# A change to a kernel

A Trainium2 kernel in raw Bass. Each change is traced through the code before it is run; then its result is given, and at the end why.

## The inputs

From the reference program:

~~~python
D_MODEL = 1024
BATCH = 1
SEQ = 1024
DEPTH = 1
DEC_BATCH = 8
DEC_SEQ = 1
PAST_LEN = 4096
PAGE_SIZE = 128
HEAD_DIM = 64
D_ATTN = D_MODEL // 2
N_HEADS = D_ATTN // HEAD_DIM
D_CONV = D_MODEL - D_ATTN
CONV_WIDTH = 3
WIN_KEYS = 128
DILATIONS = (1, 4, 16)
MAX_WINDOW = WIN_KEYS * max(DILATIONS)
N_GROUPS = 4
EXPERTS_PER_GROUP = 8
N_EXPERTS = N_GROUPS * EXPERTS_PER_GROUP
TOP_K = 2
D_EXPERT = D_MODEL // 2
MOE_BLOCK = 128
EPS = 1e-6
NEG = -1e30
kernel_name = 'hymba_dilated_shortconv_hmoe_step'
_drawn_inputs = setup_inputs
def setup_inputs(seed: int = 0) -> dict:
    key = jax.random.key(seed)
    ks = jax.random.split(key, 20)
    w_buf = min(MAX_WINDOW, PAST_LEN)
    def nrm(k, shape, scale):
        return jax.random.normal(k, shape, jnp.float32) * scale
    def gain(k, shape):
        return 1.0 + 0.01 * jax.random.normal(k, shape, jnp.float32)
    return {
        'x_prompt': nrm(ks[0], (BATCH, SEQ, D_MODEL), 1.0),
        'x_sample': nrm(ks[1], (DEC_BATCH, DEC_SEQ, D_MODEL), 1.0),
        'cache_k': nrm(ks[2], (DEPTH, DEC_BATCH, w_buf, N_HEADS, HEAD_DIM), 1.0),
        'cache_v': nrm(ks[3], (DEPTH, DEC_BATCH, w_buf, N_HEADS, HEAD_DIM), 1.0),
        'state_conv': nrm(ks[4], (DEPTH, DEC_BATCH, CONV_WIDTH - 1, D_CONV), 1.0),
        'norm_mix': gain(ks[5], (DEPTH, D_MODEL)),
        'w_in': nrm(ks[6], (DEPTH, D_MODEL, 3 * D_ATTN + 3 * D_CONV), D_MODEL ** -0.5),
        'conv_w': nrm(ks[7], (DEPTH, CONV_WIDTH, D_CONV), CONV_WIDTH ** -0.5),
        'norm_out_attn': gain(ks[8], (DEPTH, D_ATTN)),
        'norm_out_conv': gain(ks[9], (DEPTH, D_CONV)),
        'w_out': nrm(ks[10], (DEPTH, D_MODEL, D_MODEL), D_MODEL ** -0.5),
        'norm_ffn': gain(ks[11], (DEPTH, D_MODEL)),
        'w_router_group': nrm(ks[12], (DEPTH, D_MODEL, N_GROUPS), D_MODEL ** -0.5),
        'b_router_group': nrm(ks[13], (DEPTH, N_GROUPS), 0.01),
        'w_router_expert': nrm(ks[14], (DEPTH, D_MODEL, N_EXPERTS), D_MODEL ** -0.5),
        'b_router_expert': nrm(ks[15], (DEPTH, N_EXPERTS), 0.01),
        'w_gate': nrm(ks[16], (DEPTH, N_EXPERTS, D_MODEL, D_EXPERT), D_MODEL ** -0.5),
        'w_up': nrm(ks[17], (DEPTH, N_EXPERTS, D_MODEL, D_EXPERT), D_MODEL ** -0.5),
        'w_down': nrm(ks[18], (DEPTH, N_EXPERTS, D_EXPERT, D_MODEL), D_EXPERT ** -0.5),
        'norm_final': gain(ks[19], (D_MODEL,)),
    }
def setup_inputs(seed=0):
    import zlib
    import numpy as np
    out = dict(_drawn_inputs(seed))
    spreads = {}
    factors = {'norm_mix': 2.959,
     'norm_out_attn': 4.3,
     'norm_out_conv': 4.614,
     'norm_ffn': 3.223,
     'b_router_group': 8.0,
     'b_router_expert': 4.92,
     'norm_final': 5.648}
    for name, (base, spread) in spreads.items():
        noise = np.random.default_rng([zlib.crc32(name.encode()), seed]).standard_normal(out[name].shape)
        drawn = base * np.exp(spread * noise) if base else spread * noise
        out[name] = __import__('jax').numpy.asarray(drawn.astype(out[name].dtype))
    for name, factor in factors.items():
        out[name] = (out[name] * factor).astype(out[name].dtype)
    return out
~~~

## The kernel

This version passes the check below. Parts that the changes do not touch are left out, as marked.

~~~python
from contextlib import ExitStack
import numpy as np
import concourse.bass as bass
from concourse import mybir
F32 = mybir.dt.float32
F32R = mybir.dt.float32r
I32 = mybir.dt.int32
ALU = mybir.AluOpType
ACT = mybir.ActivationFunctionType
X = mybir.AxisListType.X
P = 128
D = 1024
KD = D // P
SEQ = 1024
NS = 8
NTOK = SEQ + NS
NT = SEQ // P + 1
NQ = SEQ // P
H = 8
DH = 64
DA = H * DH
MA = DA // P
# ... lines 23 to 37 left out
NEG = -1e30
# ... lines 39 to 41 left out
def constants():
# ... lines 43 to 49 left out
    dist = p + (SEQ - P) - np.arange(SEQ)[None, :]
    count = sum(((dist >= 0) & (dist % d == 0) & (dist <= d * WIN)).astype(np.int32) for d in DIL)
    amask = np.where(count > 0, np.log(np.maximum(count, 1)), NEG).astype(np.float32)
    smask = np.full((NS, NS, H), NEG, np.float32)
    smask[np.arange(NS), np.arange(NS)] = np.log(len(DIL))
    return const, amask, smask.reshape(NS, NS * H)
# ... lines 56 to 58 left out
def program(nc, a):
    with ExitStack() as ctx:
        def sb(name, shape, dt=F32):
            return ctx.enter_context(nc.sbuf_tensor(name, shape, dt))
        def sem(name):
            return ctx.enter_context(nc.semaphore(name))
        base = -(-nc.sbuf_base // 32) * 32
        def at(name, offset, shape, dt=F32):
            return nc.alloc_sbuf_tensor_at(name, [P] + list(shape), dt, offset=base + offset)[:]
        class Pack:
            def __init__(self, start, end):
                self.next, self.end = start, end
            def __call__(self, name, shape, dt=F32):
                t = at(name, self.next, shape, dt)
# ... lines 73 to 77 left out
        QT, CT, MISC, WOUT = 145408, 161920, 178432, 79872
        keep = Pack(0, XRES)
        cst = keep("cst", [4 * P + 2 * NT + 1])
        gout = keep("gout", [KD])
        cw = keep("cw", [MA, CONV])
        cstate = keep("cstate", [MA, 2, NS])
        uout = keep("uout", [MA, NS + 2])
        SROW = keep.next
        srow = keep("srow", [3, DA])[0:NS]
        stat = keep("stat", [96])
# ... lines 88 to 90 left out
        oexp = keep("oexp", [OVER + 1], I32)
        gi_s = keep("gi_s", [1], I32)[0:SLOTS]
        si_s = keep("si_s", [1], I32)[0:SLOTS]
        ident, ramp = cst[:, 0:P], cst[:, P:2 * P]
        before, ones = cst[:, 2 * P:3 * P], cst[:, 3 * P:4 * P]
        tokv = cst[:, 4 * P:4 * P + NT]
# ... lines 97 to 104 stand in the diff
        NXT, NXN = 4, 3
        pack = Pack(XRES, WEI)
        xt = [pack(f"x_tile{s}", [D]) for s in range(NXT)]
        xn = [pack(f"xn{s}", [D]) for s in range(NXN)]
        gmix = pack("gmix", [D])
        junk = pack("junk", [D])
        pack = Pack(XRES, WEI)
        kT = pack("kT", [MA, NTOK])
        v = pack("v", [NQ, DA])
        pack = Pack(WEI, QT)
        h_hi = pack("h_hi", [KD, NTOK], F32R)
        h_lo = pack("h_lo", [KD, NTOK], F32R)
        w_raw = [pack(f"w_raw{s}", [KD, P]) for s in range(3)]
        w_hi = [pack(f"w_hi{s}", [KD, P], F32R) for s in range(2)]
        w_lo = [pack(f"w_lo{s}", [KD, P], F32R) for s in range(2)]
        own = pack("own", [DA])[0:NS]
        own_sum = pack("own_sum", [H])[0:NS]
        qT = at("qT", QT, [MA, NTOK])
        cT = at("cT", CT, [MA, NTOK])
        kn = at("kn", CT, [NQ, DA])
        pack = Pack(MISC, END)
# ... lines 126 to 128 left out
        z = pack("z", [NTOK])
        vT = [pack("vT0", [NTOK]), at("vT1", cc_at, [NTOK])]
        kv = pack("kv", [2, len(DIL) * DA])
        sscore = pack("sscore", [len(DIL) + 1, NS * H])
        sprob = pack("sprob", [3 * P + NS])[0:64]
# ... lines 134 to 143 stand in the diff
        xres = at("xres", XRES, [NT, D])
        pack = Pack(WEI + 16384, WOUT)
        a_hi = [pack(f"a_hi{s}", [2 * MA, P], F32R) for s in range(2)]
        a_lo = [pack(f"a_lo{s}", [2 * MA, P], F32R) for s in range(2)]
        pack = Pack(MISC, END)
        sq = [pack(f"sq{s}", [2 * MA, P]) for s in range(2)]
        sqs = [pack(f"sq_sum{s}", [2, P]) for s in range(2)]
        h2 = [pack(f"h2_{s}", [D]) for s in range(2)]
        h2T = [pack(f"h2T{s}", [KD, P]) for s in range(2)]
        gffn = pack("gffn", [D])
        wr = pack("wr", [KD, NGRP + NE])
        rbias = pack("rbias", [NGRP + NE])
        lg = pack("lg", [NT, NGRP + NE])
        rt = Pack(MISC, TMP)
# ... lines 158 to 162 left out
        r_le, r_eq8, r_oh, r_le2 = (rt(f"rl{i}", [NT, EPG]) for i in range(4))
# ... lines 164 to 176 left out
        wg = [at(f"w_gate{s}", unit(u), [KD, DE]) for s, u in enumerate((0, 3))]
        wu = [at(f"w_up{s}", unit(u), [KD, DE]) for s, u in enumerate((1, 5))]
        wd = [at(f"w_down{s}", unit(u), [DE // P, D]) for s, u in enumerate((4, 6))]
        wg_lo = [at(f"w_gate_lo{s}", unit(u), [KD, DE], F32R) for s, u in enumerate((0, 3))]
        wu_lo = [at(f"w_up_lo{s}", unit(u), [KD, DE], F32R) for s, u in enumerate((1, 5))]
        wd_lo = [at(f"w_down_lo{s}", unit(u), [DE // P, D], F32R) for s, u in enumerate((4, 6))]
        wg_hi = at("w_gate_hi", unit(2), [KD, DE], F32R)
        wu_hi = at("w_up_hi", unit(7), [KD, DE], F32R)
        wd_hi = at("w_down_hi", unit(8), [DE // P, D], F32R)
        pack = Pack(TMP, END)
        xg = pack("x_rows", [D])[0:SLOTS]
        xT_hi = pack("xT_hi", [KD, SLOTS], F32R)
        xT_lo = pack("xT_lo", [KD, SLOTS], F32R)
        sg = pack("silu_gate", [DE])[0:SLOTS]
        ysb = pack("y_rows", [D])[0:SLOTS]
        pack = Pack(SROW, SROW + 12 * DA)
# ... lines 193 to 196 left out
        pack = Pack(WEI, QT)
        yt = [pack(f"y_tile{s}", [2, D]) for s in range(NY)]
        ot = [pack(f"out_tile{s}", [D]) for s in range(NO)]
        gfin = pack("gfin", [D])
        fjunk = pack("fjunk", [D])
        psum = ctx.enter_context(nc.psum_tensor("psum", [P, 8 * 512], F32))
        def bank(b, n=1):
            return psum[:, 512 * b:512 * (b + n)]
        h2_d = nc.dram_tensor("h2_rows", [NTOK, D], F32, kind="Internal").ap()
        y_d = nc.dram_tensor("y_rows", [2 * NTOK, D], F32, kind="Internal").ap()
# ... lines 207 to 239 left out
        spv_ready = sem("spv_ready")
        s_attn = sem("s_attn")
        s_ready = sem("s_ready")
        masked = sem("masked")
        exped = sem("exped")
# ... lines 245 to 254 stand in the diff
        a_ready = sem("a_ready")
        sq_ready = sem("sq_ready")
        sq_summed = sem("sq_summed")
        ssq_ready = sem("ssq_ready")
        std_ac_ready = sem("std_ac_ready")
# ... lines 260 to 279 left out
        class Flow:
            def __init__(self, tag):
                self.gate_in = [[sem(f"{tag}_gate_in{s}_{h}") for h in range(2)] for s in range(2)]
                self.up_in = [[sem(f"{tag}_up_in{s}_{h}") for h in range(2)] for s in range(2)]
                self.down_in = [[sem(f"{tag}_down_in{s}_{h}") for h in range(2)] for s in range(2)]
# ... lines 285 to 314 left out
        tiles = [("q", m) for m in range(MA)] + [("k", m) for m in range(MA)] + [("v", m) for m in range(MA)]
        for m in range(MA):
            tiles += [("c", m), ("u", m), ("b", m)]
        column = {"q": 0, "k": DA, "v": 2 * DA, "b": 3 * DA, "c": 3 * DA + 512, "u": 3 * DA + 1024}
# ... lines 319 to 322 left out
        for kind, m in tiles[1:]:
# ... lines 324 to 331 left out
            if (kind, m) == ("v", MA - 1):
                groups += [("kn", i, 0) for i in range(NQ)] + [("vn", MA - 1, j) for j in range(3)]
        number = {g: i for i, g in enumerate(groups)}
        taker = []
        taken = {"act": 0, "dve": 0}
        for i, g in enumerate(groups):
            e = "dve" if g[0] in "ubx" or (g[0] == "q" and i % 2) else "act"
            taken[e] += 1
            taker.append((e, taken[e]))
        def wait_emptied(eng, g):
            e, n = taker[g]
            eng.wait_ge(act_emptied if e == "act" else dve_emptied, n)
        def group_psum(g):
            return bank(g % 4)
        SCORE_AT = 5
        TURN_AT = SCORE_AT + NS
        VALUES_AT = len(tiles) - 6
# ... lines 349 to 364 stand in the diff
            def load_win(t):
                kind, m = tiles[t]
                c = column[kind] + m * P
                if t >= 3:
                    sp.wait_ge(w_ready, t - 2)
                sp.dma_start(w_raw[t % 3], a["w_in"][:, c:c + P].rearrange("(k p) n -> p k n", p=P)
                             ).then_inc(win_in[t % 3], 16)
            def load_x(t):
                if t >= NXT:
                    sp.wait_ge(xn_ready, t - NXT + 1)
                src = a["x_prompt"][t * P:(t + 1) * P, :] if t < NQ else a["x_sample"]
# ... lines 376 to 389 left out
            for t in range(3, len(tiles)):
                load_win(t)
                if tiles[t] == ("b", 1):
                    for m in range(MA):
# ... lines 394 to 397 left out
                    for i in range(NQ):
# ... lines 399 to 404 left out
            sp.dma_start(amask, a["amask"]).then_inc(mask_in, 16)
            sp.wait_ge(u_ready, MA)
# ... lines 407 to 410 left out
            for k in range(KD):
# ... lines 412 to 414 left out
            sp.dma_start(gffn, a["norm_ffn"].partition_broadcast(P)).then_inc(router_in, 16)
            sp.dma_start(wr, a["w_router"]).then_inc(router_in, 16)
            sp.dma_start(rbias, a["b_router"].partition_broadcast(P)).then_inc(router_in, 16)
            sp.wait_ge(v_out, 16)
            sp.wait_ge(pv_done, NSTEP)
# ... lines 420 to 426 stand in the diff
                for h in range(2):
                    sp.dma_start(half_of(wg[s], h), a["w_gate"][e * P:(e + 1) * P, h * HALF:(h + 1) * HALF]
                                 ).then_inc(f.gate_in[s][h], 16)
            def load_up(f, s, e):
                for h in range(2):
# ... lines 432 to 495 left out
        def _(pe):
            mm = nc.tensor.matmul
            pe.wait_ge(const_in, 16)
            def proj(g):
# ... lines 500 to 502 left out
                ps = group_psum(g)
# ... lines 504 to 541 left out
            def query_all_partitions(b):
# ... lines 543 to 546 left out
                mm(bank(4 + b % 2), ident[0:NS, b:b + 1].broadcast_to([NS, P]), srow[:, 0, :],
                   start=True, stop=True).then_inc(qb_ready, 1)
            def sample_scores_turned():
                pe.wait_ge(scored, NS + 1)
                ps = bank(6)[0:64, :]
                for r in range(3):
                    nc.tensor.transpose(ps[:, r * P:(r + 1) * P], sscore[:, r, :], ident)
                nc.tensor.transpose(ps[:, 3 * P:3 * P + NS], sscore[0:NS, 3, :], ident[0:NS, 0:NS]
                                    ).then_inc(sT_ready, 1)
            def sample_probs_turned():
                pe.wait_ge(sp_ready, 1)
                ps = bank(7)
                for r in range(3):
                    nc.tensor.transpose(ps[:, r * 64:(r + 1) * 64], sprob[:, r * P:(r + 1) * P], ident[0:64, 0:64])
                nc.tensor.transpose(ps[0:NS, 192:256], sprob[:, 3 * P:3 * P + NS], ident[0:64, 0:64]
                                    ).then_inc(spT_ready, 1)
            def sample_values(b):
                out = bank(4).rearrange("p (m c) -> p m c", m=8)
                if b == 0:
                    pe.wait_ge(spT_copied, 1)
                    for m in range(MA):
                        mm(out[:, m, :], srow[:, 2, m * P:(m + 1) * P], sprobT[0:NS, 3, :],
                           start=(m == 0), stop=False, skip_group_check=True)
                n = NS + b
                pe.wait_ge(kv_in[n % 2], 48 * (n // 2 + 1))
                for r in range(3):
                    for m in range(MA):
                        ins = mm(out[:, m, b * H:(b + 1) * H], kv[:, n % 2, r * DA + m * P:r * DA + (m + 1) * P],
                                 sprobT[:, r, b * H:(b + 1) * H], start=False, stop=(r == 2),
                                 skip_group_check=True)
# ... lines 577 to 580 left out
            for g, (kind, i, n) in enumerate(groups):
# ... lines 582 to 585 left out
                if SCORE_AT <= t < SCORE_AT + NS:
                    query_all_partitions(t - SCORE_AT)
                if t == TURN_AT:
                    sample_scores_turned()
                if t == TURN_AT + 4:
                    sample_probs_turned()
# ... lines 592 to 654 stand in the diff
                    pe.wait_ge(wo_ready, KD)
                pe.wait_ge(sq_summed, t + 1)
                if t:
                    pe.wait_ge(std_ac_ready, t)
                for c in range(2):
                    ins = mm(bank(6)[0:w, 2 * t + c:2 * t + c + 1], sqs[t % 2][:, c, 0:w], ones[:, 0:1],
# ... lines 661 to 663 left out
                for half in range(2):
                    for c in range(2):
                        g = 4 * t + 2 * half + c
                        if g >= 4:
                            pe.wait_ge(o_used, g - 3)
                        out = bank(2 * half + c)[0:w, :]
                        cols = slice(half * 512, (half + 1) * 512)
                        for m in range(c * MA, (c + 1) * MA):
                            first_m, last_m = m == c * MA, m == (c + 1) * MA - 1
                            hi, lo = a_hi[t % 2][:, m, :], a_lo[t % 2][:, m, :]
                            if w < P:
                                out = bank(2 * half + c)
                            mm(out, hi, wo_hi[:, m, cols], start=first_m, stop=False)
                            mm(out, lo, wo_hi[:, m, cols], start=False, stop=False)
                            ins = mm(out, hi, wo_lo[:, m, cols], start=False, stop=last_m)
                        ins.then_inc(o_ready, 1)
            def route(t):
# ... lines 681 to 684 left out
                for half in range(2):
                    if t >= 1:
                        pe.wait_ge(h2T_copied, 2 * t)
                    for c in range(4):
                        k = 4 * half + c
                        ins = nc.tensor.transpose(bank(4 + half)[:, c * w:(c + 1) * w],
                                                  h2[t % 2][0:w, k * P:(k + 1) * P], ident[0:w, 0:w])
# ... lines 692 to 696 left out
                for k in range(KD):
                    ins = mm(bank(7)[0:w, t * NR:(t + 1) * NR], h2T[t % 2][:, k, 0:w], wr[:, k, :],
                             start=(k == 0), stop=(k == KD - 1))
# ... lines 700 to 786 left out
        def unload_group(eng, copy, g):
            kind, i, n = groups[g]
            ps = group_psum(g)
# ... lines 790 to 803 left out
        def _(act):
            steps = [0]
            def step(ins):
                steps[0] += 1
                ins.then_inc(act_step, 1)
                act.wait_ge(act_step, steps[0])
            def square_sum(t):
                w = rows(t)
                act.wait_ge(x_in[t], 16)
                step(nc.scalar.activation(junk[0:w, :], xt[t % NXT][0:w, :], ACT.Square, accum_out=ssq_x[0:w, t:t + 1]))
                nc.scalar.activation(std_x[0:w, t:t + 1], ssq_x[0:w, t:t + 1], ACT.Sqrt, bias=eps[0:w, :],
                                     scale=1.0 / D).then_inc(std_ready, 1)
            def upper_weights(t):
# ... lines 817 to 820 left out
                nc.scalar.copy(w_hi[t % 2], w_raw[t % 3]).then_inc(w_hi_ready, 1)
# ... lines 822 to 825 left out
            for g, (kind, i, n) in enumerate(groups):
                if n == 0 and (kind, i) in tiles and tiles.index((kind, i)) + 1 < len(tiles):
                    upper_weights(tiles.index((kind, i)) + 1)
                if kind == "x":
                    w = rows(i)
                    act.wait_ge(group_done, g + 1)
                    nc.scalar.copy(h_hi[:, 4 * n:4 * n + 4, i * P:i * P + w],
# ... lines 833 to 836 left out
                if taker[g][0] == "act":
                    act.wait_ge(group_done, g + 1)
                    if kind == "q":
                        ins = nc.scalar.mul(qT[:, i, n * TC:(n + 1) * TC], group_psum(g)[:, 0:TC], DH ** -0.5)
                    elif kind == "c":
                        if i >= 1:
                            wait_emptied(act, number["u", i - 1, n])
                        else:
                            act.wait_ge(group_done, number["vn", MA - 1, 2] + 1)
                        ins = nc.scalar.copy(cc[:, n * TC:(n + 1) * TC], group_psum(g)[:, 0:TC])
                    else:
                        if kind == "v" and i >= 2:
                            act.wait_ge(group_done, number["vn", i - 2, 2] + 1)
                        ins = unload_group(act, nc.scalar.copy, g)
# ... lines 851 to 853 left out
                if tiles.index((kind, i)) == TURN_AT + 2:
                    act.wait_ge(smax_ready, 1)
                    nc.scalar.activation(sprob, bank(6)[0:64, 0:3 * P + NS], ACT.Exp, bias=sneg,
                                         accum_out=sl).then_inc(sexp_ready, 1)
                if tiles.index((kind, i)) == TURN_AT + 4:
                    act.wait_ge(spT_ready, 1)
                    nc.scalar.copy(sprobT[0:NS, 3, :], bank(7)[0:NS, 192:256])
# ... lines 861 to 904 stand in the diff
                cols = slice(t * P, t * P + w)
                nc.scalar.activation(sq[t % 2][:, 0:MA, 0:w], qT[:, :, cols], ACT.Square)
                nc.scalar.activation(sq[t % 2][:, MA:2 * MA, 0:w], cT[:, :, cols], ACT.Square).then_inc(sq_ready, 1)
                nc.scalar.copy(a_hi[t % 2][:, 0:MA, 0:w], qT[:, :, cols])
                nc.scalar.copy(a_hi[t % 2][:, MA:2 * MA, 0:w], cT[:, :, cols]).then_inc(a_hi_ready, 1)
            def roots(t):
# ... lines 911 to 914 left out
                nc.scalar.activation(std_ac[0:w, :], bank(6)[0:w, 2 * t:2 * t + 2], ACT.Sqrt, bias=eps[0:w, :],
                                     scale=1.0 / DA).then_inc(std_ac_ready, 1)
            def root_ffn(t):
# ... lines 918 to 923 left out
                step(nc.scalar.activation(h2[c][0:w, :], xres[0:w, t, :], ACT.Square, accum_out=ssq_f[0:w, c:c + 1]))
                nc.scalar.activation(std_f[0:w, c:c + 1], ssq_f[0:w, c:c + 1], ACT.Sqrt, bias=eps[0:w, :],
                                     scale=1.0 / D).then_inc(std_f_ready, 1)
            def copy_h2T(t):
                w = rows(t)
                for half in range(2):
                    act.wait_ge(h2T_ready, 2 * t + half + 1)
                    if t >= 2:
                        act.wait_ge(lg_ready, t - 1)
                    nc.scalar.copy(h2T[t % 2][:, 4 * half:4 * half + 4, 0:w],
                                   bank(4 + half)[:, 0:4 * w].rearrange("p (k t) -> p k t", k=4)
# ... lines 935 to 945 left out
            nc.scalar.activation(r_d, r_d, ACT.Exp).then_inc(gexp_ready, 1)
            act.wait_ge(vd_ready, 1)
            nc.scalar.activation(r_vd, r_vd, ACT.Exp).then_inc(vexp_ready, 1)
            def upper_rows(f, n):
                for half in range(2):
                    act.wait_ge(f.xT_ready, 2 * n + (half + 1))
                    nc.scalar.copy(xT_hi[:, 4 * half:4 * half + 4, :],
                                   bank(4 + half)[:, 0:4 * SLOTS].rearrange("p (k t) -> p k t", k=4)
                                   ).then_inc(f.xT_hi_done, 1)
            def upper_weight(dst, src, chunks, ready, landed, count):
                half = chunks // 2
                for c in range(2):
                    part = slice(c * half, (c + 1) * half)
                    act.wait_ge(landed[c], count)
                    nc.scalar.copy(dst[:, part, :], src[:, part, :]).then_inc(ready, 1)
# ... lines 961 to 969 left out
            def copy_y(f, n):
                act.wait_ge(f.y_done, n + 1)
                nc.scalar.copy(ysb, bank(2, 2)[0:SLOTS, :]).then_inc(f.y_out, 1)
# ... lines 973 to 1019 left out
            for t in range(NT):
# ... lines 1021 to 1026 left out
                nc.scalar.activation(std_f[0:w, c:c + 1], ssq_f[0:w, c:c + 1], ACT.Sqrt, bias=eps[0:w, :],
                                     scale=1.0 / D).then_inc(fin_std, 1)
        @block.vector
        def _(dve):
            vec = nc.vector
            steps = [0]
            def step(ins):
                steps[0] += 1
                ins.then_inc(dve_step, 1)
                dve.wait_ge(dve_step, steps[0])
            def normalise(t):
# ... lines 1038 to 1042 left out
                vec.scalar_tensor_tensor(out=xn[t % NXN][0:w, :], in0=xt[t % NXT][0:w, :], scalar=rst_x[0:w, t:t + 1],
                                         in1=gmix[0:w, :], op0=ALU.mult, op1=ALU.mult).then_inc(xn_ready, 1)
# ... lines 1045 to 1058 left out
            def own_scores():
# ... lines 1060 to 1062 left out
                vec.tensor_tensor(sscore[0:NS, 3, :].rearrange("p (b h) -> p b h", b=NS),
                                  ssm.rearrange("p (b h) -> p b h", b=NS),
                                  own_sum.unsqueeze(1).broadcast_to([NS, NS, H]), ALU.add).then_inc(scored, 1)
            def conv(m):
# ... lines 1067 to 1076 left out
                vec.tensor_copy(uout[:, m, :], u[:, SEQ:NTOK + 2]).then_inc(u_ready, 1)
# ... lines 1078 to 1082 left out
            for g, (kind, i, n) in enumerate(groups):
                if n == 0 and (kind, i) in tiles and tiles.index((kind, i)) + 1 < len(tiles):
                    lower_weights(tiles.index((kind, i)) + 1)
                if taker[g][0] == "dve":
                    dve.wait_ge(group_done, g + 1)
                    ps = group_psum(g)
                    if kind == "x":
# ... lines 1090 to 1092 left out
                        ins = vec.tensor_tensor(h_lo[:, 4 * n:4 * n + 4, there],
                                                ps[:, 0:4 * w].rearrange("p (k t) -> p k t", k=4),
                                                h_hi[:, 4 * n:4 * n + 4, there].bitcast(F32), ALU.subtract)
                    elif kind == "q":
                        ins = vec.tensor_scalar(qT[:, i, n * TC:(n + 1) * TC], ps[:, 0:TC], DH ** -0.5, None, ALU.mult)
                    elif kind == "u":
# ... lines 1099 to 1101 left out
                        ins = vec.tensor_tensor(u[:, 2 + n * TC:2 + (n + 1) * TC], ps[:, 0:TC],
                                                cc[:, n * TC:(n + 1) * TC], ALU.mult)
                    elif kind == "b":
                        if i == 0 and n == 0:
                            dve.wait_ge(kn_out, 16)
                        ins = vec.tensor_tensor(cT[:, i, n * TC:(n + 1) * TC], ps[:, 0:TC],
                                                z[:, n * TC:(n + 1) * TC], ALU.mult)
# ... lines 1109 to 1127 left out
                if t == TURN_AT + 1:
                    dve.wait_ge(sT_ready, 1)
                    step(vec.tensor_reduce(smx, bank(6)[0:64, 0:3 * P + NS], X, ALU.max))
                    vec.tensor_scalar(sneg, smx, -1.0, None, ALU.mult).then_inc(smax_ready, 1)
                if t == TURN_AT + 3:
                    dve.wait_ge(sexp_ready, 1)
                    step(vec.reciprocal(srl, sl))
                    vec.tensor_scalar(sprob, sprob, srl, None, ALU.mult).then_inc(sp_ready, 1)
            dve.wait_ge(spv_ready, 1)
            out = bank(4).rearrange("p (m b h) -> p m b h", m=8, b=NS)
            for m in range(MA):
                for e in range(2):
                    part = slice(e * DH, (e + 1) * DH)
# ... lines 1141 to 1187 stand in the diff
                w = rows(t)
                dve.wait_ge(sq_ready, t + 1)
                if t >= 2:
                    dve.wait_ge(ssq_ready, t - 1)
                vec.tensor_reduce(sqs[t % 2][:, :, 0:w],
                                  sq[t % 2][:, :, 0:w].rearrange("p (c m) t -> p c t m", c=2), X, ALU.add
                                  ).then_inc(sq_summed, 1)
                dve.wait_ge(a_hi_ready, t + 1)
                for c, src in enumerate((qT, cT)):
                    m = slice(c * MA, (c + 1) * MA)
# ... lines 1198 to 1200 left out
            def residual(t):
# ... lines 1202 to 1204 left out
                step(vec.reciprocal(rst_ac[0:w, :], std_ac[0:w, :]))
                for half in range(2):
                    x = xres[0:w, t, half * 512:(half + 1) * 512]
                    for c in range(2):
                        dve.wait_ge(o_ready, 4 * t + 2 * half + c + 1)
                        ins = vec.scalar_tensor_tensor(out=x, in0=bank(2 * half + c)[0:w, :], scalar=rst_ac[0:w, c:c + 1],
                                                       in1=x, op0=ALU.mult, op1=ALU.add)
                        ins.then_inc(o_used, 1)
                        dve.wait_ge(o_used, 4 * t + 2 * half + c + 1)
            def router_rows(t):
# ... lines 1215 to 1217 left out
                step(vec.reciprocal(rst_f[0:w, c:c + 1], std_f[0:w, c:c + 1]))
                vec.scalar_tensor_tensor(out=h2[c][0:w, :], in0=xres[0:w, t, :], scalar=rst_f[0:w, c:c + 1],
                                         in1=gffn[0:w, :], op0=ALU.mult, op1=ALU.mult).then_inc(h2_ready, 1)
# ... lines 1221 to 1223 left out
            for t in range(NT):
# ... lines 1225 to 1228 left out
                if t >= 1:
                    w = rows(t - 1)
                    dve.wait_ge(lg_ready, t)
                    vec.tensor_tensor(lg[0:w, t - 1, :], bank(7)[0:w, (t - 1) * NR:t * NR], rbias[0:w, :], ALU.add
# ... lines 1233 to 1340 left out
            def lower_rows(f, n):
                for half in range(2):
                    dve.wait_ge(f.xT_hi_done, 2 * n + (half + 1))
# ... lines 1344 to 1346 left out
            def lower_weight(dst, src, hi, chunks, ready, n, split):
                half = chunks // 2
                for c in range(2):
                    part = slice(c * half, (c + 1) * half)
# ... lines 1351 to 1359 left out
            def hidden(f, n):
                dve.wait_ge(f.silu_done, n + 1)
                dve.wait_ge(f.up_done, n + 1)
                vec.tensor_tensor(hid, bank(1)[0:SLOTS, :], sg, ALU.mult).then_inc(f.hid_done, 1)
# ... lines 1364 to 1410 left out
            def finish(t):
# ... lines 1412 to 1417 left out
                vec.scalar_tensor_tensor(out=ot[t % NO][0:w, :], in0=xres[0:w, t, :], scalar=rst_f[0:w, c:c + 1],
                                         in1=gfin[0:w, :], op0=ALU.mult, op1=ALU.mult).then_inc(fin_out, 1)
# ... lines 1420 to 1426 left out
        def _(pool):
# ... lines 1428 to 1437 left out
            pool.wait_ge(x_in[NQ], 16)
            for n in range(2 * NS):
# ... lines 1440 to 1444 left out
                for r, d in enumerate(DIL):
                    keys = src[b, WBUF - d * WIN:WBUF, :].rearrange("(j d) c -> j d c", d=d)[:, 0, :]
                    gp.dma_start(kv[:, n % 2, r * DA:(r + 1) * DA], keys).then_inc(kv_in[n % 2], 16)
# ... lines 1448 to 1469 left out
            gp.memset(stat[0:1, 95:96], 0.0).then_inc(all_sent, 1)
# ... lines 1471 to 1474 left out
def kernel(**inputs):
# ... lines 1476 to 1478 left out
    const, amask, smask = constants()
# ... lines 1480 to 1511 left out
~~~

## The check

Each version is built for the chip and then run in the instruction-level simulator with its race detector on. The run must end, and the outputs must be finite and agree with the reference within bounds. A version can fail by a data race, a semaphore race, a deadlock, NaN or inf, wrong values, a read of memory that it has not written, or a refusal by the build. The simulator fills memory that was never written with NaN and refuses most reads of bytes that still belong to an earlier tile.

## Change 1, to the kernel above

~~~diff
--- before.py
+++ after.py
@@ -97,8 +97,9 @@
         destv = cst[:, 4 * P + NT:4 * P + 2 * NT]
         eps = cst[:, 4 * P + 2 * NT:4 * P + 2 * NT + 1]
         ssq_x, std_x, rst_x = stat[:, 0:9], stat[:, 9:18], stat[:, 18:27]
-        mx_n, neg_n = stat[:, 27:30], stat[:, 30:33]
-        lsum, rl = stat[:, 33:65], stat[:, 80:82]
+        neg_n = stat[:, 27:31].rearrange("p (s h) -> p s h", s=2)
+        lsum = stat[:, 33:41].rearrange("p (s h) -> p s h", s=4)
+        rl = stat[:, 41:45].rearrange("p (s h) -> p s h", s=2)
         smx, sneg, sl, srl = stat[0:64, 65:66], stat[0:64, 66:67], stat[0:64, 67:68], stat[0:64, 68:69]
         std_ac, rst_ac = stat[:, 70:72], stat[:, 72:74]
         ssq_f, std_f, rst_f = stat[:, 74:76], stat[:, 76:78], stat[:, 78:80]
@@ -134,10 +135,10 @@
         sprobT = pack("sprobT", [len(DIL) + 1, NS * H])
         ssm = pack("ssm", [NS * H])[0:NS]
         pack = Pack(WEI, WOUT)
-        sm = [pack(f"scores{s}", [D]) for s in range(3)]
-        pt = [pack(f"probsT{s}", [D]) for s in range(2)]
+        sm = [pack(f"scores{s}", [2, SEQ]) for s in range(2)]
+        pt = [pack("probsT0", [2 * SEQ]), at("probsT1", MISC + 16384, [2 * SEQ])]
         amask = pack("amask", [SEQ])
-        an = [pack(f"attn{s}", [DA]) for s in range(4)]
+        weight = [pack(f"row_weight{s}", [P]) for s in range(2)]
         wo_raw = [at(f"wo_raw{s}", MISC + 4096 * s, [D]) for s in range(4)]
         wo_hi = at("wo_hi", WOUT, [KD, D], F32R)
         wo_lo = at("wo_lo", WOUT + 32768, [KD, D], F32R)
@@ -245,10 +246,11 @@
         pT_ready = sem("pT_ready")
         pT_act = sem("pT_act")
         pT_dve = sem("pT_dve")
+        rl_ready = sem("rl_ready")
+        spread = sem("spread")
+        weight_ready = sem("weight_ready")
         pv_done = sem("pv_done")
-        an_ready = sem("an_ready")
-        aT_ready = sem("aT_ready")
-        aT_copied = sem("aT_copied")
+        attended = sem("attended")
         wo_hi_ready = sem("wo_hi_ready")
         wo_ready = sem("wo_ready")
         a_hi_ready = sem("a_hi_ready")
@@ -349,16 +351,28 @@
         def values_after(t):
             n = t - VALUES_AT
             return [] if n < 0 else [0, 1] if n == 0 else [NS - 2, NS - 1] if n == 5 else [n + 1]
-        steps_of = [(b, h) for b in range(NQ) for h in range(H)]
+        steps_of = [(i, m) for i in reversed(range(NQ)) for m in range(MA)]
         NSTEP = len(steps_of)
-        PAIR = 2 * H
-        def sum_column(n):
-            i, h = steps_of[n]
-            return H * (2 * (n // PAIR % 2) + (i % 2)) + h
-        def turned(k):
-            return k, 2 * (k // 2 % 2) + k % 2
-        turn_step = {H * (k + 1) + 5: k for k in range(NQ)}
-        split_step = {36 + 3 * k: k for k in range(KD)}
+        units = []
+        first_unit = []
+        copier = []
+        copied = {"act": 0, "dve": 0}
+        for step_n, (tile, _) in enumerate(steps_of):
+            first_unit.append(len(units))
+            for part, lo in enumerate(range(0, 2 * (tile + 1), 4)):
+                e = "dve" if part % 2 else "act"
+                copied[e] += 1
+                copier.append((e, copied[e]))
+                units.append((step_n, lo, min(2 * (tile + 1), lo + 4)))
+        first_unit.append(len(units))
+        def wait_copied(eng, g):
+            e, n = copier[g]
+            eng.wait_ge(pT_act if e == "act" else pT_dve, n)
+        def units_of(n, e):
+            return [g for g in range(first_unit[n], first_unit[n + 1]) if copier[g][0] == e]
+        def unit_psum(g):
+            return bank(4 + g % 3)
+        split_step = {9 + 3 * k: k for k in range(KD)}
         block = ctx.enter_context(nc.Block())
         @block.sync
         def _(sp):
@@ -420,7 +434,6 @@
             for t in range(NT):
                 src = a["x_prompt"][t * P:(t + 1) * P, :] if t < NQ else a["x_sample"]
                 sp.dma_start(xres[0:rows(t), t, :], src).then_inc(xres_in[t], 16)
-            sp.wait_ge(aT_ready, NQ)
             def half_of(t, h):
                 return t.rearrange("p k n -> p (k n)")[:, h * HALF:(h + 1) * HALF]
             def load_gate(f, s, e):
@@ -592,63 +605,62 @@
                 for b in values_after(t):
                     sample_values(b)
             def scores(n):
-                i, h = steps_of[n]
-                m, lo = h // 2, DH * (h % 2)
-                if n >= 2:
-                    pe.wait_ge(masked, n - 1)
-                ps = bank(2 * (n % 2), 2)
+                i, m = steps_of[n]
+                if n >= 1:
+                    pe.wait_ge(masked, 2 * n)
                 width = (i + 1) * P
                 for at in range(0, width, 512):
                     w = min(512, width - at)
-                    ins = mm(ps[:, at:at + w], qT[lo:lo + DH, m, i * P:(i + 1) * P], kT[lo:lo + DH, m, at:at + w],
-                             start=True, stop=True)
-                ins.then_inc(s_ready, 1)
-            def pT_wait(n):
-                if n % 3 == 0:
-                    pe.wait_ge(pT_dve, n // 3 + 1)
-                else:
-                    pe.wait_ge(pT_act, n - n // 3)
+                    for h in range(2):
+                        head = slice(DH * h, DH * (h + 1))
+                        ins = mm(bank(2 * h, 2)[:, at:at + w], qT[head, m, i * P:(i + 1) * P], kT[head, m, at:at + w],
+                                 start=True, stop=True)
+                        if at + w == width:
+                            ins.then_inc(s_ready, 1)
             def turn_probs(n):
                 i = steps_of[n][0]
-                pe.wait_ge(exped, n + 1)
+                for g in range(first_unit[n], first_unit[n + 1]):
+                    lo, hi = units[g][1:]
+                    pe.wait_ge(exped, 2 * n + (2 if hi > i + 1 else 1))
+                    if g >= 3:
+                        wait_copied(pe, g - 3)
+                    for j in range(lo, hi):
+                        h, b = divmod(j, i + 1)
+                        ins = nc.tensor.transpose(unit_psum(g)[:, (j - lo) * P:(j - lo + 1) * P],
+                                                  sm[n % 2][:, h, b * P:(b + 1) * P], ident)
+                    ins.then_inc(pT_ready, 1)
+            def spread_sums(n):
+                pe.wait_ge(rl_ready, n + 1)
                 if n >= 1:
-                    pT_wait(n - 1)
-                ps = bank(4, 2)
+                    pe.wait_ge(attended, n)
+                for h in range(2):
+                    ins = mm(bank(7)[DH * h:DH * (h + 1), P:2 * P], rl[:, n % 2, h:h + 1].broadcast_to([P, DH]), ident,
+                             start=True, stop=True, skip_group_check=True)
+                ins.then_inc(spread, 1)
+            def weigh_values(n):
+                i, m = steps_of[n]
+                for e in ("act", "dve"):
+                    if units_of(n, e):
+                        wait_copied(pe, units_of(n, e)[-1])
                 for j in range(i + 1):
-                    ins = nc.tensor.transpose(ps[:, j * P:(j + 1) * P], sm[n % 3][:, j * P:(j + 1) * P], ident)
-                ins.then_inc(pT_ready, 1)
-            def weigh_values(n):
-                i, h = steps_of[n]
-                pT_wait(n)
-                if n >= 2:
-                    pe.wait_ge(an_ready, n - 1)
-                if n + 2 in turn_step:
-                    pe.wait_ge(aT_copied, turn_step[n + 2] + 1)
-                pair = slice(h // 2 * P, (h // 2 + 1) * P)
-                for j in range(i + 1):
-                    ins = mm(bank(6 + n % 2)[:, 0:P], pt[n % 2][:, j * P:(j + 1) * P], v[:, j, pair],
-                             start=(j == 0), stop=(j == i))
+                    for h in range(2):
+                        head = slice(DH * h, DH * (h + 1))
+                        k = h * (i + 1) + j
+                        ins = mm(bank(7)[head, 0:P], v[:, j, m * P + DH * h:m * P + DH * (h + 1)],
+                                 pt[n % 2][:, k * P:(k + 1) * P], start=(j == 0), stop=(j == i),
+                                 skip_group_check=True)
                 ins.then_inc(pv_done, 1)
-            def turn_attention(n, k):
-                a_slot = turned(k)[1]
-                pe.wait_ge(an_ready, min(n - 3, NSTEP))
-                if k and n - 4 >= NSTEP:
-                    pe.wait_ge(aT_copied, k)
-                for m in range(MA):
-                    ins = nc.tensor.transpose(bank(7)[:, m * P:(m + 1) * P], an[a_slot][:, m * P:(m + 1) * P], ident)
-                ins.then_inc(aT_ready, 1)
             for g in range(len(groups) - 4, len(groups)):
                 wait_emptied(pe, g)
             pe.wait_ge(s_attn, 1)
-            for n in range(NSTEP + 8):
+            for n in range(NSTEP + 3):
+                if 2 <= n < NSTEP + 2:
+                    turn_probs(n - 2)
                 if n < NSTEP:
                     scores(n)
-                if 3 <= n < NSTEP + 3:
+                if n >= 3:
+                    spread_sums(n - 3)
                     weigh_values(n - 3)
-                if 2 <= n < NSTEP + 2:
-                    turn_probs(n - 2)
-                if n in turn_step:
-                    turn_attention(n, turn_step[n])
             def project(t):
                 w = rows(t)
                 if t == 0:
@@ -861,44 +873,44 @@
                     nc.scalar.copy(sprobT[:, 0:3, :], bank(7)[:, 0:192].rearrange("p (r c) -> p r c", r=3)
                                    ).then_inc(spT_copied, 1)
             def copy_pT(n):
-                w = (steps_of[n][0] + 1) * P
-                act.wait_ge(pT_ready, n + 1)
                 if n >= 2:
                     act.wait_ge(pv_done, n - 1)
-                nc.scalar.copy(pt[n % 2][:, 0:w], bank(4, 2)[:, 0:w]).then_inc(pT_act, 1)
+                for g in units_of(n, "act"):
+                    lo, hi = units[g][1:]
+                    act.wait_ge(pT_ready, g + 1)
+                    nc.scalar.copy(pt[n % 2][:, lo * P:hi * P], unit_psum(g)[:, 0:(hi - lo) * P]).then_inc(pT_act, 1)
+            def copy_weight(n):
+                act.wait_ge(spread, n + 1)
+                if n >= 2:
+                    act.wait_ge(attended, n - 1)
+                nc.scalar.copy(weight[n % 2], bank(7)[:, P:2 * P]).then_inc(weight_ready, 1)
             def exponent(n):
-                i, h = steps_of[n]
-                w = (i + 1) * P
-                act.wait_ge(masked, n + 1)
-                if n >= 2 * PAIR:
-                    act.wait_ge(an_ready, n - 2 * PAIR + 1)
-                c = sum_column(n)
-                nc.scalar.activation(sm[n % 3][:, 0:w], sm[n % 3][:, 0:w], ACT.Exp, bias=neg_n[:, n % 3:n % 3 + 1],
-                                     accum_out=lsum[:, c:c + 1]).then_inc(exped, 1)
-            def copy_aT(k):
-                i = turned(k)[0]
-                act.wait_ge(aT_ready, k + 1)
-                nc.scalar.copy(qT[:, :, i * P:(i + 1) * P], bank(7).rearrange("p (m t) -> p m t", m=MA)
-                               ).then_inc(aT_copied, 1)
+                w = (steps_of[n][0] + 1) * P
+                if n >= 4:
+                    act.wait_ge(attended, n - 3)
+                for h in range(2):
+                    act.wait_ge(masked, 2 * n + h + 1)
+                    p = sm[n % 2][:, h, 0:w]
+                    nc.scalar.activation(p, p, ACT.Exp, bias=neg_n[:, n % 2, h:h + 1], scale=-1.0,
+                                         accum_out=lsum[:, n % 4, h:h + 1]).then_inc(exped, 1)
             def upper_wo(k):
                 act.wait_ge(wo_in[k % 4], 16 * (k // 4 + 1))
                 nc.scalar.activation(wo_hi[:, k, :], wo_raw[k % 4], ACT.Copy, scale=gout[:, k:k + 1]
                                      ).then_inc(wo_hi_ready, 1)
-            for n in range(NSTEP + 8):
-                if 2 <= n < NSTEP + 2 and (n - 2) % 3:
+            for n in range(NSTEP + 4):
+                if n >= 4:
+                    copy_weight(n - 4)
+                if 2 <= n < NSTEP + 2:
                     copy_pT(n - 2)
-                if n < NSTEP:
-                    exponent(n)
-                if n in turn_step:
-                    copy_aT(turn_step[n])
+                if 1 <= n < NSTEP + 1:
+                    exponent(n - 1)
                 if n in split_step:
                     upper_wo(split_step[n])
             def squares(t):
                 w = rows(t)
                 if t == 0:
                     act.wait_ge(wo_ready, KD)
-                    act.wait_ge(pT_ready, NSTEP)
-                    act.wait_ge(pv_done, NSTEP)
+                    act.wait_ge(attended, NSTEP)
                 if t >= 2:
                     act.wait_ge(o_ready, 4 * (t - 1))
                     act.wait_ge(sq_summed, t - 1)
@@ -1141,47 +1153,44 @@
                     ins = vec.tensor_copy(qT[part, m, SEQ:NTOK], out[part, m, :, 2 * m + e])
             ins.then_inc(s_attn, 1)
             def mask(n):
-                i = steps_of[n][0]
-                w = (i + 1) * P
+                w = (steps_of[n][0] + 1) * P
                 if n == 0:
                     dve.wait_ge(mask_in, 16)
-                dve.wait_ge(s_ready, n + 1)
-                if n >= 3:
-                    dve.wait_ge(pT_ready, n - 2)
-                c = n % 3
-                step(vec.tensor_tensor_reduce(sm[c][:, 0:w], bank(2 * (n % 2), 2)[:, 0:w], amask[:, SEQ - w:SEQ],
-                                              1.0, NEG, ALU.add, ALU.max, mx_n[:, c:c + 1]))
-                vec.tensor_scalar(neg_n[:, c:c + 1], mx_n[:, c:c + 1], -1.0, None, ALU.mult).then_inc(masked, 1)
+                if n >= 2:
+                    dve.wait_ge(pT_ready, first_unit[n - 1])
+                for h in range(2):
+                    dve.wait_ge(s_ready, 2 * n + h + 1)
+                    vec.tensor_tensor_reduce(sm[n % 2][:, h, 0:w], bank(2 * h, 2)[:, 0:w], amask[:, SEQ - w:SEQ],
+                                             -1.0, -NEG, ALU.add, ALU.min, neg_n[:, n % 2, h:h + 1]).then_inc(masked, 1)
             def copy_pT(n):
-                w = (steps_of[n][0] + 1) * P
-                dve.wait_ge(pT_ready, n + 1)
                 if n >= 2:
                     dve.wait_ge(pv_done, n - 1)
-                vec.tensor_copy(pt[n % 2][:, 0:w], bank(4, 2)[:, 0:w]).then_inc(pT_dve, 1)
+                for g in units_of(n, "dve"):
+                    lo, hi = units[g][1:]
+                    dve.wait_ge(pT_ready, g + 1)
+                    vec.tensor_copy(pt[n % 2][:, lo * P:hi * P], unit_psum(g)[:, 0:(hi - lo) * P]).then_inc(pT_dve, 1)
+            def invert_sums(n):
+                dve.wait_ge(exped, 2 * n + 2)
+                vec.reciprocal(rl[:, n % 2, :], lsum[:, n % 4, :]).then_inc(rl_ready, 1)
             def divide(n):
-                i, h = steps_of[n]
-                c = sum_column(n)
-                r = rl[:, n % 2:n % 2 + 1]
-                dve.wait_ge(exped, n + 1)
-                step(vec.reciprocal(r, lsum[:, c:c + 1]))
+                i, m = steps_of[n]
                 dve.wait_ge(pv_done, n + 1)
-                if n >= 2 * PAIR and n % PAIR == 0:
-                    dve.wait_ge(aT_ready, 2 * (n // PAIR - 1))
-                half = h % 2 * DH
-                vec.tensor_scalar(an[c // H][:, h * DH:(h + 1) * DH], bank(6 + n % 2)[:, half:half + DH],
-                                  r, None, ALU.mult).then_inc(an_ready, 1)
+                dve.wait_ge(weight_ready, n + 1)
+                vec.tensor_tensor(qT[:, m, i * P:(i + 1) * P], bank(7)[:, 0:P], weight[n % 2], ALU.mult
+                                  ).then_inc(attended, 1)
             def lower_wo(k):
                 dve.wait_ge(wo_hi_ready, k + 1)
                 vec.scalar_tensor_tensor(out=wo_lo[:, k, :], in0=wo_raw[k % 4], scalar=gout[:, k:k + 1],
                                          in1=wo_hi[:, k, :].bitcast(F32), op0=ALU.mult, op1=ALU.subtract
                                          ).then_inc(wo_ready, 1)
-            for n in range(NSTEP + 8):
+            for n in range(NSTEP + 4):
+                if n >= 4:
+                    divide(n - 4)
+                if 2 <= n < NSTEP + 2:
+                    invert_sums(n - 2)
+                    copy_pT(n - 2)
                 if n < NSTEP:
                     mask(n)
-                if 3 <= n < NSTEP + 3:
-                    divide(n - 3)
-                if 2 <= n < NSTEP + 2 and (n - 2) % 3 == 0:
-                    copy_pT(n - 2)
                 if n in split_step:
                     lower_wo(split_step[n])
             def lower_attention(t):
~~~

### Trace

1. Hunks in order.
 - `stat`: `neg_n` columns 27:31, `lsum` 33:41, `rl` 41:45.
 - Buffers: `sm` becomes two `[2, SEQ]` tiles, `pt[1]` sits at `MISC + 16384`, `weight` is added, `an` removed.
 - Semaphores: `rl_ready`, `spread`, `weight_ready`, `attended` replace `an_ready`, `aT_ready`, `aT_copied`.
 - Schedule: steps are (tile, head pair), tiles from 7 down; `units` of up to four blocks use banks 4 to 6.
 - Sync: `sp.wait_ge(aT_ready, NQ)` goes.
 - PE: scores in banks 0 to 3; `spread_sums` and `weigh_values` in bank 7.
 - ACT: unit copies, `copy_weight`, and exp with `scale=-1.0`.
 - DVE: negated mask, `invert_sums`, `divide` into `qT`.

2. Space. `sm` takes 16384 bytes, `pt[0]` 8192, `amask` 4096 and `weight` 1024, in all 29696. The old buffers took 12288 + 8192 + 4096 + 8192 = 32768 in the same pack, so this shrinks. `stat` ranges 27:31, 33:41 and 41:45 are disjoint and stay below 65.

3. Does `probsT1` (MISC+16384 to MISC+24576) hit live data? `wo_raw` ends at MISC+16384. The `kv` and `vT0` bytes there are last read by PE in `sample_values` and earlier groups. The first `pt[1]` copy waits on `pT_ready`, which PE raises after `pe.wait_ge(s_attn, 1)`, and `s_attn` follows `spv_ready`. Later `h2` and `h2T` writes come after `act.wait_ge(attended, NSTEP)`. Closed.

4. Does dropping the `aT_ready` wait expose a buffer? Sync still waits `pv_done` for NSTEP, which covers the last reads of kT, v, `sm` and `pt`, since the Trainium skill's tensor-engine page says matmuls complete in program order. The last `divide` still reads `weight[1]`, at WEI+28672. That place is also `a_lo`'s, and the unit addresses are left out. The printed lines show no conflict.

5. Schedule numbers. NSTEP = 8·4 = 32. Step 0 has tile 7: 16 blocks, units 0 to 3, alternating act and dve. Unit 1 has `hi` = 8, not above i+1 = 8, so it needs `exped` ≥ 1; unit 2 needs 2. For tile 0 the only unit has lo 0, hi 2, copied by act, and needs both exponents. `units_of(n, "dve")` is empty there and guarded by `if units_of(n, e)`. Unit g waits for the copy of g-3, the previous tenant of bank 4 + g%3. Closed.

6. Mask arithmetic. With scale -1.0 and `ALU.min` from 1e30, `sm` holds -(s+mask) and `neg_n` the negated maximum. `exp(-1·sm + neg_n)` is exp(s+mask-max). Masked entries are finite and go to 0. The old two-step negation is folded in consistently, if the scale precedes the reduction; the builder's definition is not printed.

7. Slot reuse. `mask(n)` rewrites `sm[n%2]` and `neg_n[n%2]` after `pT_ready` ≥ `first_unit[n - 1]`, so all turns of n-2 are done, and their last unit waited on both exponents. `lsum[n%4]` is rewritten after `attended` ≥ n-3, which implies `invert_sums(n-4)`. For `rl[n%2]`: DVE trip n+2 runs `divide(n-2)` first, which waits `weight_ready`, which implies `spread_sums(n-2)`. `weight[n%2]` is guarded by `attended` ≥ n-1. Closed.

8. Deadlock? At trip 10 PE turns step 8, needing `exped` 18 from ACT trip 9, which needs mask 8 from DVE trip 8. Units of step 8 need copies on ACT trip 10 and DVE trip 10. Before those, DVE runs `divide(6)`, needing weigh 6 (PE trip 9) and `copy_weight(6)` (ACT trip 10, first); ACT needs spread 6 (PE trip 9). PE then needs `masked` 20, from mask 9 on DVE trip 9, and spread 7 needs `attended` 7, from that `divide(6)`. Every edge points back. First trips: spread 0 at PE trip 3 needs invert 0 at DVE trip 2. Last: PE ends at trip 34 with weigh 31, and ACT and DVE at trip 35 with copy and divide 31. No cycle.

9. Banks 0 to 3. Head 0 uses 0 and 1, head 1 uses 2 and 3. `mask` on h=0 can read banks 0 and 1 while PE fills 3, a different bank. `scores(n)` waits `masked` ≥ 2n. Closed.

10. Operands. `spread_sums` uses a stride-0 stationary column, as `query_all_partitions` does, and writes `rl[t]` to 64 partitions per head at starts 0 and 64. `weigh_values` gives transposed rows: out[d, t] over the head's 64 columns. `start=True` in bank 7 clears bits, not data, so the spread sums survive for their reader. `divide` takes one PSUM and one SBUF input.

11. Bank 7. PE issues `ins.then_inc(spread, 1)` and goes straight into `weigh_values(n)`, which writes `bank(7)[head, 0:P]`. Its only waits are `wait_copied` for the units of n. ACT meanwhile does `act.wait_ge(spread, n + 1)` and reads `bank(7)[:, P:2 * P]` over all partitions. Is the copy ordered before the weighing?
 The pT copies of n are ACT trip n+2; `copy_weight(n)` is ACT trip n+4, so `wait_copied` does not cover it.
 Is it ordered after? `copy_weight(n)` waits only `spread` and `attended` ≥ n-1, never `pv_done` for n. ACT trips n+2 and n+3 wait on `pv_done` up to n only, which is weigh n-1.
 For n = 0: PE trip 3 raises spread 1 and starts 16 matmuls in bank 7, quadrants 0 to 3; ACT trip 4 reads the same bank and quadrants on `spread` ≥ 1. Neither waits for the other, in any trip up to n = 31.

12. Does it matter, with columns 0:128 against 128:256? The Trainium skill's PSUM page says a TensorE write and a ScalarE read in one bank and quadrant collide even at disjoint columns, with an error and wrong data. `project` fits this: `pe.wait_ge(std_ac_ready, t)` holds a write to new columns of bank 6 until ACT has read the earlier ones.

13. Other bank 7 pairs. `spread_sums(n+1)` waits `attended` ≥ n+1, so DVE's read of n is finished. ACT's read and DVE's read of n are ordered by `weight_ready`. Only the pair of step 11 is loose.

14. Forecast: values, slots and waits otherwise hold together and no cycle is seen. The unordered PE write and ACT read in bank 7 exists on every step, so a bank conflict reported as a data race is expected first. The residual doubt is whether the detector compares banks or only bytes.

Verdict before the run: it fails with a data race (chance of passing: 22 in 100).

### Result

The version failed with a data race.

~~~text
PsumBankConflict: PSUM bank conflict (core 0): Activation READ(psum) and the earlier PE WRITE(psum) both use PSUM bank 7, partitions 0-31, and nothing orders them: the earlier instruction is PE instruction #2053 and engine Activation is only synchronized with PE instructions through #2042.
Prior Instruction I-3040 :  PE Matmult out=[dt.float32@psum_set+3584:[[4096, 64], [1, 128]]] in=[dt.float32@probsT0_99_set+640:[[2048, 128], [1, 128]], dt.float32@v_72_set+2560:[[4096, 128], [1, 64]]] start_tensor_calc=False stop_tensor_calc=False tile_size=(128, 64) tile_position=(0, 0) 
Current Instruction I-8294 : ACT TensorCopy wait:S[spread]>=1 out=[dt.float32@row_weight0_102_set:[[128, 128], [1, 128]]] in=[dt.float32@psum_set+3712:[[4096, 128], [1, 128]]]  update:S[weight_ready]++1
~~~

## Trying a fix

Step 11 found this fault. Activation's READ is the first `copy_weight`, waiting only `S[spread]>=1`; the WRITE, PE instruction #2053, is a `weigh_values` matmul reading `probsT0`. PE is known only through #2042. `weigh_values` must first wait for `weight_ready`; step 13 found no second loose pair.

~~~diff
--- before.py
+++ after.py
@@ -640,4 +640,5 @@
             def weigh_values(n):
                 i, m = steps_of[n]
+                pe.wait_ge(weight_ready, n + 1)
                 for e in ("act", "dve"):
                     if units_of(n, e):
~~~

The wait puts every weighing in bank 7 after ACT's read of the same step. The new risk is a cycle: PE trip n+3 now needs ACT trip n+4's first action. Before it, ACT needs only turns of n+1, already issued in that PE trip, `pv_done` n and mask n+2, so no edge points forward. `divide(n-2)` is also earlier. A fault in left-out address lines remains possible. Chance of passing: 87 in 100.

The patched version passed the check.

The pass shows no remaining bank conflict; the patched version was not run on a chip. The patch cures the fault, and keeps the change's design. It gives up the overlap of ACT's copy with the weighing of that step. `copy_weight` waiting for `pv_done` n + 1 would order the pair too. The forecast's "ACT needs only" is false: at `split_step` trips ACT also waits for `wo_in`.

## Why change 1 failed

The rule that decides is the PSUM one of the Trainium skill: a TensorE write and a ScalarE read in one bank and quadrant must be ordered, disjoint columns included; where the two overlap in time on a chip, `PSUM_COLLISION` is raised and the reader mostly gets wrong data. Before the change, `weigh_values` waited for `an_ready` n - 1 before refilling its bank, and for `aT_copied` where bank 7 had held turned attention.

The trace in hindsight. The forecast of the trace was right; step 11 decided it and step 12 supplied the rule. Step 4 is false in "`weight[1]`, at WEI+28672": 16384 + 8192 + 4096 = 28672 is `weight[0]`, and `weight[1]` is at WEI+29184. Both lie inside `a_lo[1]`, which spans 28672 to 32768, so the overlap it named stands. Step 3's account of the last readers of `kv` and `vT0`, and step 4's unit addresses, rest on left-out lines. The message settles step 14's doubt: the detector compares banks, not only bytes. The pass of the patched version shows no second fault in the slots and waits of steps 3 to 10.

To carry over. When a change packs two PE results into one PSUM bank and quadrant at different columns, check that the reader of the first is ordered after the matmuls of the second, or that PE waits for the reader before it issues them, because collisions go by bank and quadrant.
